# A change to a kernel

A Trainium2 kernel in raw Bass. Each change is traced through the code before it is run; then its result is given, and at the end why.

## The inputs

From the reference program:

~~~python
D_MODEL = 1024
BATCH = 1
SEQ = 256
DEPTH = 1
CHUNK = 64
Q_BLOCK = 128
MIX_WIDTH = D_MODEL
POOL_WIDTH = MIX_WIDTH // 2
POOL_WINDOWS = (2, 4, 8, 16)
POOL_GROUPS = len(POOL_WINDOWS)
POOL_GROUP_DIM = POOL_WIDTH // POOL_GROUPS
ATTN_WIDTH = MIX_WIDTH - POOL_WIDTH
DIFF_HEAD_DIM = 64
V_HEAD_DIM = 2 * DIFF_HEAD_DIM
N_DIFF_HEADS = ATTN_WIDTH // V_HEAD_DIM
IN_WIDTH = POOL_WIDTH + 3 * ATTN_WIDTH
D_FF = 2816
CONV_WIDTH = 3
ROPE_THETA = 10000.0
EPS = 1e-6
D_MIX = 2 * D_MODEL
SSD_WIDTH = D_MIX // 2
SSD_HEAD_DIM = 64
SSD_HEADS = SSD_WIDTH // SSD_HEAD_DIM
SSD_GROUPS = 2
SSD_STATE = 128
SSD_CONV = 4
SSD_XBC = SSD_WIDTH + 2 * SSD_GROUPS * SSD_STATE
ML_WIDTH = D_MIX - SSD_WIDTH
ML_HEADS = 8
ML_HEAD_DIM = ML_WIDTH // ML_HEADS
ML_CONV = 4
IN_COLS = (SSD_WIDTH + SSD_XBC + SSD_HEADS) + (4 * ML_WIDTH + 2 * ML_HEADS)
MOE_GROUPS = 4
EXPERTS_PER_GROUP = 8
N_EXPERTS = MOE_GROUPS * EXPERTS_PER_GROUP
TOP_K = 2
D_EXPERT = D_MODEL // 2
STAB_INIT = -1e30
def setup_inputs(seed=0):
    out = dict(first_inputs(seed))
    for name, value in second_inputs(seed + 1).items():
        if name != "x":
            out[name + "_2"] = value
    return out
def setup_inputs(seed=0):
    import zlib
    import numpy as np
    out = dict(_drawn_inputs(seed))
    spreads = {}
    factors = {'lambda_k2': 4.926,
     'conv_b': 2.695,
     'ml_conv_b_2': 3.43,
     'ml_i_bias_2': 64.0,
     'ml_norm_w_2': 12.517,
     'router_e_b_2': 24.151,
     'norm_f_w_2': 8.023,
     'lambda_q1': 3.803,
     'ssd_conv_b_2': 4.544,
     'ssd_norm_w_2': 4.34,
     'norm2_w_2': 3.085,
     'router_g_b_2': 5.183}
    for name, (base, spread) in spreads.items():
        noise = np.random.default_rng([zlib.crc32(name.encode()), seed]).standard_normal(out[name].shape)
        drawn = base * np.exp(spread * noise) if base else spread * noise
        out[name] = __import__('jax').numpy.asarray(drawn.astype(out[name].dtype))
    for name, factor in factors.items():
        out[name] = (out[name] * factor).astype(out[name].dtype)
    return out
~~~

## The kernel

This version passes the check below. Parts that the changes do not touch are left out, as marked.

~~~python
from contextlib import ExitStack
import numpy as np
import concourse.bass as bass
from concourse import mybir
P = 128
T = 2
S = 256
D = 1024
ALU = mybir.AluOpType
ACT = mybir.ActivationFunctionType
F32 = mybir.dt.float32
F32R = mybir.dt.float32r
I32 = mybir.dt.int32
AX = mybir.AxisListType.X
EPS = 1e-6
# ... lines 16 to 53 left out
def constants():
# ... lines 55 to 77 left out
    pool = np.zeros((P, 4, 384), np.float32)
    t = np.arange(S)
    for g, w in enumerate((2, 4, 8, 16)):
# ... lines 81 to 84 left out
    return c, pool.reshape(P, 1536)
# ... lines 86 to 89 left out
HALF_C = ((0, 128), (128, 384))
def numbered(names):
    return {n: i + 1 for i, n in enumerate(names)}
COL = numbered([(s, j) for s in ("mix", "attn", "ffn", "n1", "ssd0", "ssd1", "ml0", "ml1", "n2")
                for j in range(4 if s in ("mix", "ffn", "n1", "n2") else 2)])
# ... lines 95 to 102 stand in the diff
P_ROUTE = numbered(["counts", "gates"])
HROW = numbered(["mix", "ffn", "n1", "n2"])
TOK0 = numbered(["q", "k", "v", "p", "z0", "z1", "v0", "v1", "o0", "o1", "wm0", "wm1", "we0", "we1"])
MLS = [4, 5, 4, 5, 4, 5, 4, 4]
# ... lines 107 to 110 left out
FT0 = numbered([("up", g) for g in range(NG)] + [("xbc", c) for c in range(6)]
               + [(n, c) for c in range(4) for n in ("mq", "mk")])
CVT = numbered([("xbc", c, f) for c in range(6) for f in range(2)]
               + [(n, c, f) for c in range(4) for n in ("mq", "mk") for f in range(2)])
def piece_list():
    names = [(n, kh) for n in ("q", "k", "v", "p") for kh in range(2)]
    names += [("wo", c, kh) for kh in range(2) for c in range(2)]
# ... lines 118 to 130 left out
PI = {n: i for i, n in enumerate(PIECES)}
# ... lines 132 to 160 left out
        self.sem, self.n = sem, 0
    def up(self):
        self.n += 1
        return self.sem
def bc(ap, *shape):
    return ap.broadcast_to(list(shape))
def build(nc, a, out):
    ctx = ExitStack()
    with ctx:
        def sb(name, *shape, dt=F32):
            return ctx.enter_context(nc.sbuf_tensor(name, [P, *shape], dt))
        def sem(name):
            return ctx.enter_context(nc.semaphore("s_" + name))
        raw = [sb(f"raw{i}", PC) for i in range(RAW)]
        WH = [sb(f"WH{i}", PC, dt=F32R) for i in range(HL)]
        WL = [sb(f"WL{i}", PC, dt=F32R) for i in range(HL)]
        HTH, HTL = sb("HTH", 8, S, dt=F32R), sb("HTL", 8, S, dt=F32R)
        MXH, MXL = sb("MXH", 8, S, dt=F32R), sb("MXL", 8, S, dt=F32R)
        wsh, wsl = sb("wsh", 288, dt=F32R), sb("wsl", 288, dt=F32R)
        cn = sb("cn", NCN)
        pt = sb("pt", NPT)
        br = sb("br", NBR)
        X = sb("X", T, D)
# ... lines 184 to 190 stand in the diff
        def big(at, *shape):
            n = int(np.prod(shape))
            v = BIG[:, at:at + n]
            if len(shape) == 2:
# ... lines 195 to 201 left out
            return pt[:, PT[name] + i:PT[name] + i + n]
        def brow(name, n):
            return br[:, BR[name]:BR[name] + n]
        smat = [2]
# ... lines 206 to 212 stand in the diff
        lm = small(6)
        mx, nm, sums, rc, cc, esq = small(4), small(8), small(16), small(2), small(2), small(8)
        os_, orr = small(8), small(8)
        G = small(64).rearrange("p (t c) -> p t c", t=T)
        LE = small(64).rearrange("p (t c) -> p t c", t=T)
        DTv, AL = (small(n).rearrange("p (t c) -> p t c", t=T) for n in (32, 48))
# ... lines 219 to 225 stand in the diff
        ZZ, XBCT, XS, VV = big(0, T, D), big(2048, 12, S), big(5120, T, D), big(7168, T, D)
        pool_a = BIG[:, 9216:10752]
        pool_w = BIG[:, 10752:11264].rearrange("p (g c) -> p g c", g=4)
        ang, kk, kc = (XBCT[:, 0, 64 * i:64 * i + 64].rearrange("p (t f) -> p t f", t=T) for i in range(3))
        sin, cos = (XBCT[:, 1, 64 * i:64 * i + 64].rearrange("p (t f) -> p t f", t=T) for i in range(2))
        QKR = ZZ
        RT8 = XS.rearrange("p t (i s) -> p (t i) s", s=S)
# ... lines 233 to 239 left out
        CB = TMP[:, :, 0:384]
# ... lines 241 to 245 left out
        EE = [big(9216 + 768 + 384 * i, 384) for i in range(3)]
        OG = XBCT[:, 0:8, :].rearrange("p (t a) b -> p t (a b)", t=T)
# ... lines 248 to 250 left out
        YM = XS
# ... lines 252 to 278 left out
        YACC = [big(8 * NS + 512 * NT * i, NT, 512) for i in range(2)]
# ... lines 280 to 289 left out
        def heads4(v, t, g):
            return v[:, t, g * 512:(g + 1) * 512].rearrange("p (h c) -> p h c", h=4)
# ... lines 292 to 302 left out
        p_used, p_cols, p_tok0, p_rt, p_score, p_pmean, p_pmix, p_prob, p_av, p_ft0, p_sp, p_spT, p_cb, p_xsT, p_cum = (
            sem("p_" + n) for n in ("used", "cols", "tok0", "rt", "score", "pmean", "pmix", "prob", "av", "ft0", "sp",
                                    "spT", "cb", "xsT", "cum"))
        p_seg, p_y, p_mld, p_mls, p_mlT, p_mlv, p_route, p_gat, p_selT, p_hidT, p_back = (
# ... lines 307 to 310 left out
        a_cvi, a_cvs, a_cth, a_whs, a_sptv, a_ln, a_aexp, a_zs, a_xsc, a_sege, a_vv, a_og, a_gsq, a_emx, a_stc, a_ogt, \
            a_nexp, a_csq, a_cum = (sem("a_" + n) for n in ("cvi", "cvs", "cth", "whs", "sptv", "ln", "aexp", "zs", "xsc",
                                                     "sege", "vv", "og", "gsq", "emx", "stc", "ogt", "nexp", "csq", "cum"))
        a_route, a_xst, a_selT, a_xch, a_sg, a_hih, a_tmpc, a_yh = (
            sem("a_" + n) for n in ("route", "xst", "selT", "xch", "sg", "hih", "tmpc", "yh"))
        v_wl, v_ms, v_h0, v_coll, v_ang, v_ropm, v_rope, v_lam, v_nm, v_rec, v_sm, v_pml, v_ors, v_on, \
# ... lines 317 to 328 stand in the diff
            def load_piece(i, src):
                if i >= RAW:
                    if is_whole(i - RAW):
                        e.wait_ge(p_used, i - RAW + 1)
# ... lines 333 to 339 left out
            for t in range(T):
                e.dma_start(X[:, t, :], a["x"][t * P:(t + 1) * P, :]).then_inc(d_x[t], 16)
# ... lines 342 to 344 left out
            e.dma_start(sm[:, 0:2].bitcast(I32), a["positions"]).then_inc(d_pos, 16)
# ... lines 346 to 349 left out
            e.dma_start(gb, a["norm_final_g"].partition_broadcast(P)).then_inc(d_gb, 16)
# ... lines 351 to 353 left out
            e.wait_ge(p_cols, COL["ml1", 1])
            e.dma_start(iota, a["iota"].partition_broadcast(P)).then_inc(d_iota, 16)
            e.wait_ge(a_sq, SQ["n2", 1])
            e.dma_start(wr_raw, a["wrt"]).then_inc(d_wrt, 16)
            e.wait_ge(v_route, V_ROUTE["h2l"])
            e.dma_start(gbf, a["norm_f_w_2"].partition_broadcast(P)).then_inc(d_gbf, 16)
# ... lines 360 to 389 left out
            for t in range(T):
                e.wait_ge(v_fo, t + 1)
                e.dma_start(out[t * P:(t + 1) * P, :], X[:, t, :]).then_inc(d_out, 16)
            e.wait_ge(d_out, 16 * T)
        def scalar(e):
            own = Count(own_a)
            def split(i):
                if i >= HL:
                    e.wait_ge(p_used, i - HL + 1 if not is_whole(i - HL) else i - 2 * HL + 1)
                e.wait_ge(d_raw[i % RAW], 16 * (i // RAW + 1))
                e.activation(WH[i % HL][:, :], raw[i % RAW][:, :], ACT.Copy).then_inc(a_wh, 1)
            def squares(name, sem_x, x0):
                for t in range(T):
# ... lines 403 to 405 left out
                    e.activation(cvf, X[:, t, :], ACT.Square, accum_out=ss[:, t:t + 1]).then_inc(a_sq, 1)
            def row1(name):
                e.wait_ge(g_rstd, RSTD[name, 1])
                e.activation(H[:, 1, :], X[:, 1, :], ACT.Copy, scale=rs[:, 1:2]).then_inc(a_h1, 1)
# ... lines 410 to 416 left out
            def evac(name, t, piece):
                if t == 0:
                    e.wait_ge(p_tok0, TOK0[name])
                else:
                    e.wait_ge(p_used, piece + 1)
            e.dma_start(br[:, :], a["br"].partition_broadcast(P)).then_inc(d_br, 16)
# ... lines 423 to 498 left out
            for t in range(T):
                e.activation(sqv[t], bank[t][:, :], ACT.Square).then_inc(a_osq, 1)
# ... lines 501 to 508 left out
            for g in range(NG + 1):
                if g < NG:
                    split(PI["gate", g] + 2)
                    split(PI["val", g] + 2)
                    for f in range(2):
# ... lines 514 to 529 left out
                        e.activation(MXH[:, 2 * (g % 2) + f, :], ub[:, 1, :], ACT.Copy).then_inc(a_uph, 1)
# ... lines 531 to 537 left out
            def conv(kind, c, banks, between=None):
                cw, cb, n = (("ssd_conv_w_2", "ssd_conv_b_2", 12) if kind == "xbc"
                             else ("ml_conv_w_2", "ml_conv_b_2", 16))
                for f in range(2):
# ... lines 542 to 546 left out
                    elif kind != "xbc" and k > 14:
                        e.wait_ge(v_qk, k - 14)
# ... lines 549 to 560 left out
                    e.wait_ge(v_cvt, k)
# ... lines 562 to 565 left out
            for c in range(6):
                if c == 3:
                    e.wait_ge(d_wsm, 16)
                    e.activation(wsh[:, 0:256], ws_raw, ACT.Copy).then_inc(a_whs, 1)
                if c == 5:
                    e.wait_ge(p_sp, 1)
                    e.activation(TMP[0:32, 0, 0:256], bank[0][0:32, 0:256], ACT.Copy).then_inc(a_sptv, 1)
                conv("xbc", c, (6, 7) if c % 2 else (4, 5))
            e.wait_ge(v_lem, 1)
# ... lines 575 to 578 left out
            def z_job(c):
                for kh in range(2):
                    split(PI[f"z{c}", kh] + 2)
                for t in range(T):
                    evac(f"z{c}", t, PI[f"z{c}", 1])
                    e.activation(ZZ[:, t, c * 512:(c + 1) * 512], bank[6 + t][:, :], ACT.Silu).then_inc(a_zs, 1)
            z_job(0)
            for t in range(T):
                for b in range(2):
                    e.wait_ge(p_xsT, 2 * t + b + 1)
                    e.activation(XS[:, t, b * 512:(b + 1) * 512], bank[4 + b][:, :], ACT.Copy).then_inc(a_xsc, 1)
            e.wait_ge(p_cb, 2)
            e.wait_ge(d_cn2, 16)
            e.activation(esel, cn[0:48, CN["esel"]:CN["esel"] + 24], ACT.Copy).then_inc(a_cum, 1)
            e.activation(ident_r, ident, ACT.Copy).then_inc(a_cum, 1)
            e.activation(neg_r, const("neg", 384), ACT.Copy).then_inc(a_cum, 1)
            e.wait_ge(p_cum, P_CUM["turned"])
            e.activation(rowsT, bank[1][0:48, 0:256], ACT.Copy).then_inc(a_cum, 1)
            z_job(1)
            def gated_squares(g):
                for t in range(T):
                    k = 2 * g + t
                    e.wait_ge(v_gz, k + 1)
                    if k > 1:
                        e.wait_ge(a_gsq, k - 1)
# ... lines 604 to 629 stand in the diff
                e.wait_ge(p_mld, h + 1)
                if h == 0:
                    e.wait_ge(v_cum, V_CUM["nmx"])
                if h > 1:
                    e.wait_ge(p_mlT, h - 1)
                for t, (c0, c1) in enumerate(HALF_C):
                    e.activation(DD[h % 2][:, c0:c1], bank[4 + h % 2][:, c0:c1], ACT.Exp,
                                 bias=nmx[:, t, h:h + 1]).then_inc(a_emx, 1)
            def ml_turned(h):
                e.wait_ge(p_mlT, h + 1)
# ... lines 640 to 650 stand in the diff
            ml_exp(0)
            for h in range(8):
                if h < 7:
                    ml_exp(h + 1)
# ... lines 655 to 657 left out
                    split(PI["wm0", h - 6] + 2)
                    ml_turned(h)
                if h == 0:
                    e.activation(nmt, nmt, ACT.Exp).then_inc(a_nexp, 1)
# ... lines 662 to 673 stand in the diff
            split(PI["we", 1, 0] + 2)
            squares("n2", (v_xa, v_xa), (7, 8))
            row1("n2")
            columns("n2", "norm2_w_2", 0, (4, 5, 6, 7), HTH)
            e.wait_ge(d_wrt, 16)
            e.activation(wsh[:, 0:288], wr_raw, ACT.Copy).then_inc(a_whs, 1)
            e.wait_ge(v_h0, HROW["n2"])
            e.wait_ge(a_h1, HROW["n2"])
            e.activation(H2H, H[:, :, :], ACT.Copy).then_inc(a_route, 1)
            e.wait_ge(p_sp, 2)
            e.activation(TMP[0:36, 1, 0:256], bank[4][0:36, 0:256], ACT.Copy).then_inc(a_sptv, 1)
# ... lines 685 to 701 left out
            for j in range(3):
                n = min(4, 2 * NT - 4 * j)
                e.wait_ge(p_selT, j + 1)
                e.activation(SELT[:, 2 * j:2 * j + n // 2, :].rearrange("p a b -> p (a b)"),
                             bank[(7, 4, 5)[j]][:, 0:128 * n], ACT.Copy).then_inc(a_selT, 1)
            def turn_hidden(u):
# ... lines 708 to 710 left out
                e.activation(HIH[u % 2], bank[TBK][:, 0:256].rearrange("p (k c) -> p k c", k=2),
                             ACT.Copy).then_inc(a_hih, 1)
                e.activation(TMP[:, u % 2, 0:256], bank[TBK][:, 256:512], ACT.Copy).then_inc(a_tmpc, 1)
            def unit(u):
# ... lines 715 to 720 left out
                for i in range(2):
                    xs4 = XST[i].rearrange("p k (t c) -> p k t c", t=NT)
                    e.activation(XCH[u % 2][:, 4 * i:4 * i + 4, :].unsqueeze(2), xs4[:, :, bass.ds(tile[u], 1), :],
                                 ACT.Copy).then_inc(a_xch, 1)
# ... lines 725 to 762 left out
            for j in range(NT):
                for hf in range(2):
                    i = 2 * j + hf
                    e.activation(WH[i // 4][:, (i % 4) * 512:(i % 4 + 1) * 512], YACC[hf][:, j, :],
                                 ACT.Copy).then_inc(a_yh, 1)
            squares("out", (v_xadd, v_xadd), (10, 12))
        def vector(e):
            own = Count(own_v)
            def split(i):
                e.wait_ge(a_wh, splits_before(i) + 1)
                r, h, l = raw[i % RAW][:, :], WH[i % HL], WL[i % HL]
                e.tensor_tensor(l[:, :], r, h[:, :].bitcast(F32), ALU.subtract).then_inc(v_wl, 1)
            def mean_eps(dst, src, n):
                return e.tensor_scalar(dst, src, 1.0 / n, EPS, ALU.mult, ALU.add)
# ... lines 777 to 791 left out
            def evac(name, t, piece):
                if t == 0:
                    e.wait_ge(p_tok0, TOK0[name])
                else:
                    e.wait_ge(p_used, piece + 1)
# ... lines 797 to 912 left out
            sv = sums.rearrange("p (h c) -> p c h", c=4)[:, 0:2, :]
# ... lines 914 to 940 left out
            for g in range(NG + 1):
                if g < NG:
                    split(PI["gate", g] + 2)
                    split(PI["val", g] + 2)
                    for f in range(2):
# ... lines 946 to 962 left out
                        e.tensor_tensor(MXL[:, 2 * (g % 2) + f, :], ub[:, 1, :],
                                        MXH[:, 2 * (g % 2) + f, :].bitcast(F32), ALU.subtract).then_inc(v_mxl, 1)
# ... lines 965 to 968 left out
            for t in range(T):
                e.wait_ge(a_sq, SQ["fin", t])
                mean_eps(rs[:, t:t + 1], ss[:, t:t + 1], D).then_inc(v_ms, 1)
            e.wait_ge(d_gb, 16)
            for t in range(T):
                e.wait_ge(g_rstd, RSTD["fin", t])
# ... lines 975 to 979 left out
            def conv(kind, c, banks):
                cw, n = ("ssd_conv_w_2", 12) if kind == "xbc" else ("ml_conv_w_2", 16)
                for f in range(2):
# ... lines 983 to 987 left out
                    for tap, sh in ((2, 1), (1, 2), (0, 3)):
# ... lines 989 to 994 left out
                        else:
                            m.then_inc(v_cvt, 1)
                    if f:
                        split(PI[kind, c] + 2)
                    if kind != "xbc":
# ... lines 1000 to 1002 left out
                        e.scalar_tensor_tensor(out=dst, in0=u2, scalar=1.0, in1=u, op0=ALU.add,
                                               op1=ALU.mult).then_inc(v_qk, 1)
            for c in range(6):
                if c == 3:
                    e.wait_ge(a_whs, 1)
                    e.tensor_tensor(wsl[:, 0:256], ws_raw, wsh[:, 0:256].bitcast(F32),
                                    ALU.subtract).then_inc(v_wsl, 1)
                conv("xbc", c, (6, 7) if c % 2 else (4, 5))
            e.wait_ge(p_spT, 1)
            for t in range(T):
                e.tensor_tensor(G[:, t, :], bank[1][:, t * 64:t * 64 + 32], brow("ssd_dt_bias_2", 32),
                                ALU.add).then_inc(v_gv, 1)
            e.wait_ge(v_gv, 2)
            e.scalar_tensor_tensor(out=LE, in0=G, scalar=-1.0, in1=G, op0=ALU.mult, op1=ALU.max).then_inc(v_lem, 1)
            e.wait_ge(a_ln, 1)
            e.scalar_tensor_tensor(out=DTv, in0=G[:, :, 0:16], scalar=0.0, in1=LE[:, :, 0:16], op0=ALU.max,
                                   op1=ALU.add).then_inc(own.up(), 1)
            e.scalar_tensor_tensor(out=LF, in0=G[:, :, 24:32], scalar=0.0, in1=LE[:, :, 24:32], op0=ALU.min,
                                   op1=ALU.subtract).then_inc(v_lf, 1)
# ... lines 1022 to 1024 left out
            e.tensor_tensor(ADT, DTv, bc(AV.unsqueeze(1), P, T, 16), ALU.mult).then_inc(v_adt, 1)
            for kh in range(2):
                split(PI["z0", kh] + 2)
            for g in range(2):
                e.wait_ge(p_cb, g + 1)
                e.tensor_tensor(CB[:, g, :], bank[4 + g][:, 0:384], ux, ALU.mult).then_inc(v_cbv, 1)
# ... lines 1031 to 1033 left out
            e.tensor_scalar(csn, CS[:, :, 0:16], -1.0, None, ALU.mult).then_inc(v_cum, 1)
            e.tensor_tensor(rv, IG, CS[:, :, 16:24], ALU.subtract).then_inc(own.up(), 1)
# ... lines 1036 to 1039 left out
            e.tensor_tensor(RWr[:, :, 16:32], CS[:, :, 0:16], RW[:, :, 0:16], ALU.subtract)
            e.wait_ge(own.sem, own.n)
            e.tensor_tensor(RWr[:, :, 40:48], rv, RW[:, :, 32:40], ALU.subtract).then_inc(v_cum, 1)
            e.wait_ge(a_xsc, 4)
            for t in range(T):
                e.tensor_tensor(XDT[:, t, :].rearrange("p (h c) -> p h c", h=16),
                                XS[:, t, :].rearrange("p (h c) -> p h c", h=16),
                                bc(DTv[:, t, :].unsqueeze(2), P, 16, 64), ALU.mult).then_inc(v_xd, 1)
            split(PI["z1", 0] + 2)
            e.wait_ge(p_cum, P_CUM["turned"])
# ... lines 1050 to 1065 stand in the diff
                e.wait_ge(g_rstd, RSTD[f"ssd{g}"])
                for t in range(T):
                    yv = XS[:, t, g * 512:(g + 1) * 512]
                    e.tensor_scalar(yv, yv, grs[:, 2 * g + t:2 * g + t + 1], None, ALU.mult).then_inc(v_gn, 1)
# ... lines 1070 to 1077 stand in the diff
                        e.wait_ge(p_y, h - 2)
# ... lines 1079 to 1103 stand in the diff
                e.wait_ge(p_mls, h + 1)
                e.wait_ge(a_emx, 2 * h + 2)
                for t, (c0, c1) in enumerate(HALF_C):
                    m = e.tensor_tensor_reduce(DDi[:, c0:c1], bank[MLS[h]][:, c0:c1], DDi[:, c0:c1], KS, 0.0, ALU.mult,
                                               ALU.add, den[:, t, h:h + 1])
                    if t:
                        m.then_inc(v_sv, 1)
            def x_add(name, t, w, c, piece):
# ... lines 1112 to 1164 stand in the diff
            for h in range(8):
                ml_sums(h)
                if h < 6:
# ... lines 1168 to 1193 stand in the diff
            for c in range(2):
                for t in range(T):
                    x_add(f"we{c}", t, 4 + 2 * c + t, c, PI["we", c, 1])
            row0("n2")
            columns("n2", "norm2_w_2", 0, (4, 5, 6, 7), HTH, HTL)
            e.wait_ge(a_whs, 2)
            e.tensor_tensor(wsl[:, 0:288], wr_raw, wsh[:, 0:288].bitcast(F32), ALU.subtract).then_inc(v_wsl, 1)
            e.wait_ge(a_route, A_ROUTE["h2h"])
            e.tensor_tensor(H2L, H[:, :, :], H2H.bitcast(F32), ALU.subtract).then_inc(v_route, 1)
            e.wait_ge(p_spT, 2)
            e.wait_ge(v_route, V_ROUTE["h2l"])
            for t in range(T):
                e.tensor_tensor(L[:, t, :], bank[5][:, t * 64:t * 64 + 36], brow("router_g_b_2", 36),
                                ALU.add).then_inc(own.up(), 1)
            def bt(v, n):
                return bc(v.unsqueeze(2), P, T, n)
            def after():
                e.wait_ge(own.sem, own.n)
            def top1(vals, n, iot, mval, onehot):
                eq, idx = (topq, topi) if n == 32 else (topq[:, :, 0:n], topi)
                after()
                e.reduce_max(mval, vals, AX).then_inc(own.up(), 1)
# ... lines 1216 to 1218 left out
                e.scalar_tensor_tensor(out=eq, in0=eq, scalar=-100.0, in1=bc(iot.unsqueeze(1), P, T, n),
                                       op0=ALU.mult, op1=ALU.add).then_inc(own.up(), 1)
                after()
                e.tensor_reduce(idx[:, :, 0], eq, AX, ALU.min).then_inc(own.up(), 1)
# ... lines 1223 to 1225 left out
            e.tensor_tensor(ge2, L[:, :, 0:4], bt(gmx, 4), ALU.subtract).then_inc(v_route, 1)
            after()
            e.tensor_scalar(goh, goh, 1.0, 1e30, ALU.subtract, ALU.mult).then_inc(own.up(), 1)
            after()
            for t in range(T):
                e.tensor_tensor(el[:, t, :].rearrange("p (g c) -> p g c", g=4),
                                L[:, t, 4:36].rearrange("p (g c) -> p g c", g=4),
                                bc(goh[:, t, :].unsqueeze(2), P, 4, 8), ALU.add).then_inc(own.up(), 1)
            top1(el, 32, const("iota", 32, 4), m1_, oh1)
            after()
            e.scalar_tensor_tensor(out=el, in0=oh1, scalar=-2e30, in1=el, op0=ALU.mult,
                                   op1=ALU.add).then_inc(own.up(), 1)
            top1(el, 32, const("iota", 32, 4), m2_, oh2)
            after()
            e.tensor_tensor(MM, oh1, oh2, ALU.add).then_inc(v_route, 1)
# ... lines 1241 to 1243 left out
            e.tensor_tensor_scan(inc, ones[:, 0:32], cnt, 0.0, ALU.mult, ALU.add).then_inc(own.up(), 1)
            after()
            e.tensor_tensor(off, inc, cnt, ALU.subtract).then_inc(own.up(), 1)
            e.tensor_scalar(fits, cnt, 128.0, None, ALU.is_le).then_inc(own.up(), 1)
            e.memset(pad, 0.0).then_inc(own.up(), 1)
            for b in range(1, NT):
# ... lines 1250 to 1260 left out
                e.reduce_sum(pad[:, 0:1], t1, AX).then_inc(own.up(), 1)
# ... lines 1262 to 1267 left out
                e.tensor_tensor(pad[:, 2:3], pad[:, 2:3], pad[:, 0:1], ALU.add).then_inc(own.up(), 1)
# ... lines 1269 to 1271 left out
                e.tensor_tensor(OI, OI, bc(t1.unsqueeze(1), P, 2, 32), ALU.subtract).then_inc(own.up(), 1)
# ... lines 1273 to 1287 left out
            e.tensor_tensor_scan(US, bc(ones[:, 0:1], P, 32 * NT), FLf, 0.0, ALU.mult, ALU.add).then_inc(own.up(), 1)
# ... lines 1289 to 1291 left out
            for i, code in enumerate(("ecode", "tcode")):
# ... lines 1293 to 1295 left out
                e.reduce_sum(TB[:, i:i + 1], FLf, AX).then_inc(own.up(), 1)
# ... lines 1297 to 1360 left out
            def gather_y(u):
                for hf in range(2):
                    yv = YACC[hf][:, bass.ds(tile[u], 1), :]
                    if u:
                        e.wait_ge(v_yg, 2 * u - 1 + hf)
                    e.tensor_tensor(yv, bank[YB[hf]][:, :].unsqueeze(1), yv, ALU.add).then_inc(v_yg, 1)
            def turn_hidden(u):
# ... lines 1368 to 1370 left out
                e.tensor_tensor(HIL[u % 2], bank[TBK][:, 0:256].rearrange("p (k c) -> p k c", k=2),
                                HIH[u % 2].bitcast(F32), ALU.subtract).then_inc(v_hil, 1)
# ... lines 1373 to 1428 left out
            e.wait_ge(g_yz, 2)
# ... lines 1430 to 1434 left out
            for j in range(NT):
                for hf in range(2):
# ... lines 1437 to 1439 left out
                    e.tensor_tensor(l, YACC[hf][:, j, :], h.bitcast(F32), ALU.subtract).then_inc(v_yl, 1)
            e.wait_ge(p_back, 1)
            add_to_x((0, 1, 2, 3))
            for t in range(T):
                e.wait_ge(a_sq, SQ["out", t])
                mean_eps(rs[:, t:t + 1], ss[:, t:t + 1], D).then_inc(v_ms, 1)
            e.wait_ge(d_gbf, 16)
            for t in range(T):
                e.wait_ge(g_rstd, RSTD["out", t])
                e.scalar_tensor_tensor(out=X[:, t, :], in0=X[:, t, :], scalar=rs[:, t:t + 1], in1=gbf, op0=ALU.mult,
                                       op1=ALU.mult).then_inc(v_fo, 1)
        def gpsimd(e):
            def power(v, k):
                e.wait_ge(v_ms, k)
                e.tensor_tensor(v, v, const("mh", v.shape[1]), ALU.pow).then_inc(g_rstd, 1)
            def row_powers(name):
                for t in range(T):
                    power(rs[:, t:t + 1], RSTD[name, t])
            e.wait_ge(d_cn, 16)
            row_powers("mix")
            for t in range(T):
                power(orr[:, 4 * t:4 * t + 4], RSTD["attn", t])
            row_powers("ffn")
            row_powers("fin")
            row_powers("n1")
            e.wait_ge(v_xd, 2)
# ... lines 1466 to 1477 stand in the diff
                e.memset(v, 0.0).then_inc(g_yz, 1)
            row_powers("out")
        def tensor(e):
            def three(out_, ah, al, bh, bl, start, stop):
# ... lines 1482 to 1484 left out
            def warm(n, w):
                for _ in range(n):
# ... lines 1487 to 1510 left out
            def tok_half(lh, ll, i, kh, banks, free=(), tok0=False, cols=None, ready=None, between=None):
                wh, wl = piece(i, 4)
                for t in range(T):
                    if free:
                        e.wait_ge(free[t][0], free[t][1])
                    for k in range(4):
                        if t == 0:
                            col_ready(cols, 4 * kh + k)
                        if ready and t == 0:
                            e.wait_ge(*ready[k])
                        ts = slice(t * 128, (t + 1) * 128)
                        p = three(bank[banks[t]][:, :], lh[:, 4 * kh + k, ts], ll[:, 4 * kh + k, ts], wh[:, k, :],
                                  wl[:, k, :], kh == 0 and k == 0, kh == 1 and k == 3)
                    if t:
                        p.then_inc(p_used, 1)
                    elif tok0:
                        p.then_inc(p_tok0, 1)
                    if t == 0 and between:
                        between()
# ... lines 1530 to 1632 left out
            e.wait_ge(v_coll, COL["attn", 1])
# ... lines 1634 to 1659 left out
            def small_proj(n, k):
                h, l = (v[:, 0:8 * n].rearrange("p (k n) -> p k n", k=8) for v in (wsh, wsl))
                e.wait_ge(v_wsl, k)
# ... lines 1663 to 1689 left out
            e.wait_ge(v_lf, 1)
            e.wait_ge(v_adt, 1)
# ... lines 1692 to 1695 left out
            def turn_rows():
                e.wait_ge(v_cum, V_CUM["rows"])
# ... lines 1698 to 1702 left out
            def turn_max():
                e.wait_ge(v_cum, V_CUM["max"])
# ... lines 1705 to 1707 left out
            for t in range(T):
                for b in range(2):
                    if t:
                        e.wait_ge(a_xsc, b + 1)
                    else:
                        e.wait_ge(v_cbv, b + 1)
# ... lines 1714 to 1718 left out
            tok_half(HTH, HTL, PI["z1", 1], 1, (6, 7), tok0=True, between=turn_max)
# ... lines 1720 to 1722 left out
            def ssd_seg(h):
                if h < 2:
                    e.wait_ge(a_xsc, 3 + h)
                else:
                    e.wait_ge(v_mn, h - 1)
                e.matmul(bank[4 + h % 2][:, 0:256], row_of(h), rowsT, start=True, stop=True).then_inc(p_seg, 1)
            def ssd_y(h):
                hb, hc, ee = h // 8, (h % 8) * 64, EE[h % 3]
                xd0, xd1 = XDT[:, 0, h * 64:(h + 1) * 64], XDT[:, 1, h * 64:(h + 1) * 64]
                e.wait_ge(v_ww, h + 1)
                e.matmul(bank[hb][:, hc:hc + 64], ee[:, 0:128], xd0, start=True, stop=True)
                e.matmul(bank[2 + hb][:, hc:hc + 64], ee[:, 128:256], xd0, start=True, stop=False)
                e.matmul(bank[2 + hb][:, hc:hc + 64], ee[:, 256:384], xd1, start=False, stop=True).then_inc(p_y, 1)
# ... lines 1736 to 1751 stand in the diff
                    e.wait_ge(v_mn, 15 + h)
                else:
                    e.wait_ge(v_sv, h - 1)
                e.matmul(b[:, 0:384], ident_r, neg_r, start=True, stop=False)
                e.matmul(b[:, 0:128], row_of(16 + h), rowsT[:, 0:128], start=False, stop=False)
                e.matmul(b[:, 128:384], row_of(16 + h), rowsT, start=False, stop=True).then_inc(p_mld, 1)
            def ml_s(h):
# ... lines 1759 to 1762 left out
                elif h == 7:
                    e.wait_ge(v_sv, 7)
                else:
                    e.wait_ge(a_stc, h)
                e.wait_ge(v_qk, 4 * (h // 2) + 4)
                e.matmul(b[:, 0:128], q[:, 0:128], k[:, 0:128], start=True, stop=True)
                e.matmul(b[:, 128:384], q[:, 128:256], k, start=True, stop=True).then_inc(p_mls, 1)
            def ml_y(h):
# ... lines 1771 to 1774 left out
                e.wait_ge(v_sv, h + 1)
                for j in range(3):
                    m = e.transpose(bank[MLY[h]][:, j * 128:(j + 1) * 128], DD[h % 2][:, j * 128:(j + 1) * 128],
                                    ident)
                m.then_inc(p_mlT, 1)
            def ml_v(h):
# ... lines 1781 to 1786 stand in the diff
            def conv(kind, c, free, between=None):
                feature_tiles(PI[kind, c], (6, 7), 0, free, True, between)
            def cvt_free(kind, c):
                k = CVT[kind, c, 0]
                return (v_cvt, k - 2), (v_cvt, k - 1)
            conv("mq", 0, ((a_og, 3), (a_og, 4)))
            columns(XS[:, :, 512:1024], (0, 2), ((v_gn, 3), (v_gn, 4)),
                    ((v_coll, COL["ssd0", 0]), (v_coll, COL["ssd0", 1])))
# ... lines 1795 to 1802 left out
            e.wait_ge(v_coll, COL["ssd1", 1])
            for h in range(8):
# ... lines 1805 to 1807 left out
                else:
                    k = CVT["mk", 3, 0]
                    tok_half(MXH, MXL, PI["wm0", h - 6], h - 6, (6, 7), () if h > 6 else ((v_cvt, k), (v_cvt, k + 1)),
                             tok0=h > 6, between=lambda: next_head(h))
# ... lines 1812 to 1816 left out
            e.wait_ge(v_coll, COL["ml0", 1])
# ... lines 1818 to 1820 left out
            e.wait_ge(v_coll, COL["ml1", 1])
# ... lines 1822 to 1976 left out
~~~

## The check

Each version is built for the chip and then run in the instruction-level simulator with its race detector on. The run must end, and the outputs must be finite and agree with the reference within bounds. A version can fail by a data race, a semaphore race, a deadlock, NaN or inf, wrong values, a read of memory that it has not written, or a refusal by the build. The simulator fills memory that was never written with NaN and refuses most reads of bytes that still belong to an earlier tile.

## Change 1, to the kernel above

~~~diff
--- before.py
+++ after.py
@@ -95,8 +95,8 @@
 P_CUM = numbered(["sums", "turned", "max"])
 V_CUM = numbered(["bias", "rows", "max", "nmx"])
 A_CUM = numbered(["sel", "ident", "neg", "rows"])
-RSTD = numbered([(s, t) for s in ("mix", "attn", "ffn", "fin", "n1") for t in range(T)] + ["ssd0", "ssd1"]
-                + [(s, t) for s in ("ml0", "ml1", "n2", "out") for t in range(T)])
+RSTD = numbered([(s, t) for s in ("mix", "attn", "ffn", "fin", "n1") for t in range(T)]
+                + ["ssd0", "ssd1", "ml0", "ml1"] + [(s, t) for s in ("n2", "out") for t in range(T)])
 SQ = numbered([(s, t) for s in ("mix", "ffn", "fin", "n1", "n2", "out") for t in range(T)])
 V_ROUTE = numbered(["h2l", "ge2", "mm", "units", "dm", "gates"])
 A_ROUTE = numbered(["h2h", "ge2", "dm"])
@@ -184,7 +184,7 @@
         H = sb("H", T, D)
         TMP = sb("TMP", 2, 512)
         CV = sb("CV", 4, S)
-        sm = sb("sm", 400)
+        sm = sb("sm", 416)
         RND = sb("RND", 792, dt=F32R)
         BIG = sb("BIG", 11264)
         bank = [ctx.enter_context(nc.psum_tensor(f"bank{i}", [P, 512], F32)) for i in range(8)]
@@ -206,7 +206,7 @@
         def small(n):
             v = sm[:, smat[0]:smat[0] + n]
             smat[0] += n
-            assert smat[0] <= 400
+            assert smat[0] <= 416
             return v
         ss, rs = small(2), small(2)
         posf = small(2)
@@ -219,7 +219,7 @@
         AV, ADT, LF = small(16), AL[:, :, 0:16], AL[:, :, 16:24]
         gss, grs = small(4), small(4)
         nmt, nmx, den = (small(16).rearrange("p (t h) -> p t h", t=T) for _ in range(3))
-        mu, va = (small(16).rearrange("p (b h) -> p b h", b=4) for _ in range(2))
+        vmean, dsq, va = (small(16).rearrange("p (g t h) -> p g t h", g=2, t=T) for _ in range(3))
         TBI = small(4).bitcast(I32)
         gs = [small(1) for _ in range(2)]
         IG = G[:, :, 16:24]
@@ -317,12 +317,12 @@
             v_xadd, v_upg, v_upt, v_upm, v_mxl, v_fx = (
                 sem("v_" + n) for n in ("wl", "ms", "h0", "coll", "ang", "ropm", "rope", "lam", "nm", "rec",
                                         "sm", "pml", "ors", "on", "xadd", "upg", "upt", "upm", "mxl", "fx"))
-        v_cvt, v_qk, v_wsl, v_gv, v_lem, v_lf, v_adt, v_cbv, v_xd, v_ww, v_gz, v_gn, v_cum, v_mn, v_sv, v_ymd, v_cen, \
+        v_cvt, v_qk, v_wsl, v_gv, v_lem, v_lf, v_adt, v_cbv, v_xd, v_ww, v_gz, v_gn, v_cum, v_mn, v_sv, \
             v_gh, v_xa = (sem("v_" + n) for n in ("cvt", "qk", "wsl", "gv", "lem", "lf", "adt", "cbv", "xd", "ww",
-                                                  "gz", "gn", "cum", "mn", "sv", "ymd", "cen", "gh", "xa"))
+                                                  "gz", "gn", "cum", "mn", "sv", "gh", "xa"))
         v_route, v_sel, v_xst, v_gm, v_xc, v_gs, v_hid, v_hil, v_yg, v_yl, v_fo = (
             sem("v_" + n) for n in ("route", "sel", "xst", "gm", "xc", "gs", "hid", "hil", "yg", "yl", "fo"))
-        g_rstd, g_xsd, g_yz = (sem("g_" + n) for n in ("rstd", "xsd", "yz"))
+        g_rstd, g_xsd, g_vm, g_vc, g_yz = (sem("g_" + n) for n in ("rstd", "xsd", "vm", "vc", "yz"))
         own_v, own_a = (sem("own_" + n) for n in "va")
         s_join = sem("join")
         def sync(e):
@@ -604,26 +604,25 @@
                     e.activation(cvf[:, t * 512:(t + 1) * 512], XS[:, t, g * 512:(g + 1) * 512], ACT.Square,
                                  accum_out=gss[:, k:k + 1]).then_inc(a_gsq, 1)
             fill = [(n, kh) for n in ("v0", "v1", "o0", "o1") for kh in range(2)]
-            for h in range(17):
-                if h < 16:
+            for pair, (n, kh) in enumerate(fill):
+                for h in (2 * pair, 2 * pair + 1):
                     e.wait_ge(v_mn, h + 1)
                     e.activation(EE[h % 3], EE[h % 3], ACT.Exp).then_inc(a_sege, 1)
-                if h % 2 == 0 and h < 16:
-                    n, kh = fill[h // 2]
-                    split(PI[n, kh] + 2)
-                    if kh:
-                        c = int(n[1])
-                        for t in range(T):
-                            evac(n, t, PI[n, 1])
-                            if n[0] == "v":
-                                e.activation(VV[:, t, c * 512:(c + 1) * 512], bank[6 + t][:, :],
-                                             ACT.Copy).then_inc(a_vv, 1)
-                            else:
-                                e.activation(OG[:, t, c * 512:(c + 1) * 512], bank[6 + t][:, :],
-                                             ACT.Copy).then_inc(a_og, 1)
-                if h == 9:
+                split(PI[n, kh] + 2)
+                c = int(n[1])
+                for t in range(T if kh else 0):
+                    evac(n, t, PI[n, 1])
+                    if n[0] == "v":
+                        for i in range(4):
+                            m = e.activation(VV[:, t, (4 * c + i) * 128:(4 * c + i + 1) * 128],
+                                             bank[6 + t][:, i * 128:(i + 1) * 128], ACT.Copy,
+                                             accum_out=vmean[:, c, t, i:i + 1])
+                        m.then_inc(a_vv, 1)
+                    else:
+                        e.activation(OG[:, t, c * 512:(c + 1) * 512], bank[6 + t][:, :], ACT.Copy).then_inc(a_og, 1)
+                if pair == 5:
                     gated_squares(0)
-                elif h == 13:
+                elif pair == 7:
                     columns("ssd0", "ssd_norm_w_2", 0, (0, 2), MXH[:, 0:4, :])
             gated_squares(1)
             def ml_exp(h):
@@ -640,11 +639,10 @@
                 if h > 1:
                     e.wait_ge(p_mlv, h - 1)
                 e.activation(ST[h % 2], bank[MLY[h]][:, 0:384], ACT.Copy).then_inc(a_stc, 1)
-            def centre_squares(g):
+            def value_squares(g):
+                e.wait_ge(p_mlv, 4 * g + 4)
                 for t in range(T):
-                    e.wait_ge(v_cen, 2 * g + t + 1)
-                    e.activation(TMP[:, t, :].rearrange("p (h c) -> p h c", h=4), heads4(YM, t, g),
-                                 ACT.Square).then_inc(a_csq, 1)
+                    e.activation(TMP[:, t, :], bank[2 * t + g][:, :], ACT.Square).then_inc(a_csq, 1)
             conv("mq", 0, (6, 7))
             columns("ssd1", "ssd_norm_w_2", 4, (0, 2), MXH[:, 4:8, :])
             conv("mk", 0, (6, 7))
@@ -662,12 +660,12 @@
                 elif h == 3:
                     e.wait_ge(a_og, 4)
                     e.activation(OG, OG, ACT.Tanh, scale=0.5).then_inc(a_ogt, 1)
-                elif h == 5:
-                    centre_squares(0)
+                elif h == 4:
+                    value_squares(0)
                 elif h == 6:
                     columns("ml0", "ml_norm_w_2", 0, (0, 2), HTH[:, 0:4, :])
+            value_squares(1)
             split(PI["wm1", 0] + 2)
-            centre_squares(1)
             split(PI["wm1", 1] + 2)
             split(PI["we", 0, 0] + 2)
             columns("ml1", "ml_norm_w_2", 4, (0, 2), HTH[:, 4:8, :])
@@ -1050,16 +1048,15 @@
             e.tensor_tensor_scan(cmax, bc(ones[0:8, 0:1], 8, 256), bank[2][0:8, 0:256], -3.0e38, ALU.mult,
                                  ALU.max).then_inc(v_cum, 1)
             split(PI["z1", 1] + 2)
-            def gated(g):
+            def gated(g, t):
                 e.wait_ge(p_y, 8 * g + 8)
                 if g == 0:
                     e.wait_ge(g_xsd, 2)
                     e.wait_ge(a_zs, 4)
-                for t in range(T):
-                    yv, zv = XS[:, t, g * 512:(g + 1) * 512], ZZ[:, t, g * 512:(g + 1) * 512]
-                    e.tensor_tensor(yv, bank[2 * t + g][:, :], yv, ALU.add).then_inc(own.up(), 1)
-                    e.wait_ge(own.sem, own.n)
-                    e.tensor_tensor(yv, yv, zv, ALU.mult).then_inc(v_gz, 1)
+                yv, zv = XS[:, t, g * 512:(g + 1) * 512], ZZ[:, t, g * 512:(g + 1) * 512]
+                e.tensor_tensor(yv, bank[2 * t + g][:, :], yv, ALU.add).then_inc(own.up(), 1)
+                e.wait_ge(own.sem, own.n)
+                e.tensor_tensor(yv, yv, zv, ALU.mult).then_inc(v_gz, 1)
             def group_norm(g):
                 e.wait_ge(a_gsq, 2 * g + 2)
                 mean_eps(grs[:, 2 * g:2 * g + 2], gss[:, 2 * g:2 * g + 2], 512).then_inc(v_ms, 1)
@@ -1070,8 +1067,8 @@
             fill = [(n, kh) for n in ("v0", "v1", "o0", "o1") for kh in range(2)]
             e.wait_ge(v_cbv, 2)
             e.wait_ge(v_cum, V_CUM["bias"])
-            for h in range(17):
-                if h < 16:
+            for pair in range(8):
+                for h in (2 * pair, 2 * pair + 1):
                     ee, b = EE[h % 3], bank[4 + h % 2]
                     e.wait_ge(p_seg, h + 1)
                     if h > 2:
@@ -1079,25 +1076,25 @@
                     e.tensor_scalar(ee[:, 0:256], b[:, 0:256], csn[:, 0, h:h + 1], 0.0, ALU.add, ALU.min)
                     e.tensor_scalar(ee[:, 256:384], b[:, 128:256], csn[:, 1, h:h + 1], 0.0, ALU.add,
                                     ALU.min).then_inc(v_mn, 1)
-                if h:
-                    ee = EE[(h - 1) % 3]
-                    e.wait_ge(a_sege, h)
-                    e.tensor_tensor(ee, ee, CB[:, (h - 1) // 8, :], ALU.mult).then_inc(v_ww, 1)
-                if h % 2 == 0 and h < 16:
-                    split(PI[fill[h // 2]] + 2)
-                if h == 2:
+                split(PI[fill[pair]] + 2)
+                for h in (2 * pair, 2 * pair + 1):
+                    ee = EE[h % 3]
+                    e.wait_ge(a_sege, h + 1)
+                    e.tensor_tensor(ee, ee, CB[:, h // 8, :], ALU.mult).then_inc(v_ww, 1)
+                if pair == 1:
                     e.wait_ge(p_cum, P_CUM["max"])
                     e.tensor_scalar(nmx, bank[3][:, 0:16].rearrange("p (t c) -> p t c", t=T), -1.0, None,
                                     ALU.mult).then_inc(own.up(), 1)
                     e.wait_ge(own.sem, own.n)
                     e.tensor_tensor(nmt, nmx, CS[:, :, 16:24], ALU.subtract).then_inc(v_cum, 1)
-                if h == 9:
-                    gated(0)
-                elif h == 11:
+                if pair in (4, 5):
+                    gated(0, pair - 4)
+                elif pair == 6:
                     group_norm(0)
-                elif h == 13:
+                elif pair == 7:
                     columns("ssd0", "ssd_norm_w_2", 0, (0, 2), MXH[:, 0:4, :], MXL[:, 0:4, :])
-            gated(1)
+            for t in range(T):
+                gated(1, t)
             group_norm(1)
             def ml_sums(h):
                 DDi = DD[h % 2]
@@ -1112,53 +1109,34 @@
                 xv = X[:, t, c * 512:(c + 1) * 512]
                 evac(name, t, piece)
                 e.tensor_tensor(xv, bank[w][:, :], xv, ALU.add).then_inc(v_xa, 1)
-            def divide(g):
-                d4, n4 = den[:, :, 4 * g:4 * g + 4], nmt[:, :, 4 * g:4 * g + 4]
+            def head_scales(g):
+                d4 = den[:, :, 4 * g:4 * g + 4]
                 e.wait_ge(v_sv, 4 * g + 4)
                 e.scalar_tensor_tensor(out=d4, in0=d4, scalar=-1.0, in1=d4, op0=ALU.mult,
                                        op1=ALU.max).then_inc(own.up(), 1)
                 e.wait_ge(own.sem, own.n)
                 e.wait_ge(a_nexp, 1)
-                e.tensor_tensor(d4, d4, n4, ALU.max).then_inc(own.up(), 1)
+                e.tensor_tensor(d4, d4, nmt[:, :, 4 * g:4 * g + 4], ALU.max).then_inc(own.up(), 1)
                 e.wait_ge(own.sem, own.n)
-                e.reciprocal(d4, d4).then_inc(own.up(), 1)
+                e.tensor_tensor(dsq[:, g], d4, d4, ALU.mult).then_inc(own.up(), 1)
                 e.wait_ge(own.sem, own.n)
+                e.tensor_scalar(dsq[:, g], dsq[:, g], 4 * EPS, 1e-37, ALU.mult, ALU.max).then_inc(own.up(), 1)
                 e.wait_ge(p_mlv, 4 * g + 4)
+                e.wait_ge(a_ogt, 1)
                 for t in range(T):
-                    e.tensor_tensor(heads4(YM, t, g), bank[2 * t + g][:, :].rearrange("p (h c) -> p h c", h=4),
-                                    bc(d4[:, t, :].unsqueeze(2), P, 4, 128), ALU.mult).then_inc(v_ymd, 1)
-                for t in range(T):
-                    e.wait_ge(v_ymd, 2 * g + t + 1)
-                    e.reduce_sum(mu[:, 2 * t + g, :], heads4(YM, t, g), AX).then_inc(own.up(), 1)
-                for t in range(T):
-                    b = 2 * t + g
-                    e.wait_ge(own.sem, own.n - 1)
-                    e.tensor_scalar(mu[:, b, :], mu[:, b, :], 1.0 / 128, None, ALU.mult).then_inc(own.up(), 1)
-            def centre(g, after):
+                    e.wait_ge(a_csq, 2 * g + t + 1)
+                    e.scalar_tensor_tensor(out=YM[:, t, g * 512:(g + 1) * 512], in0=OG[:, t, g * 512:(g + 1) * 512],
+                                           scalar=1.0, in1=bank[2 * t + g][:, :], op0=ALU.add,
+                                           op1=ALU.mult).then_inc(own.up(), 1)
+                e.reduce_sum(va[:, g], TMP[:, :, :].rearrange("p t (h c) -> p t h c", h=4), AX).then_inc(own.up(), 1)
+                e.wait_ge(own.sem, own.n)
+                e.scalar_tensor_tensor(out=va[:, g], in0=va[:, g], scalar=4.0 / 128, in1=dsq[:, g], op0=ALU.mult,
+                                       op1=ALU.add).then_inc(v_ms, 1)
+            def scale_heads(g):
+                e.wait_ge(g_rstd, RSTD[f"ml{g}"])
                 for t in range(T):
                     yv = heads4(YM, t, g)
-                    if t == 0:
-                        e.wait_ge(own.sem, after)
-                    e.tensor_tensor(yv, yv, bc(mu[:, 2 * t + g, :].unsqueeze(2), P, 4, 128),
-                                    ALU.subtract).then_inc(v_cen, 1)
-                for t in range(T):
-                    b = 2 * t + g
-                    e.wait_ge(a_csq, 2 * g + t + 1)
-                    e.reduce_sum(va[:, b, :], TMP[:, t, :].rearrange("p (h c) -> p h c", h=4),
-                                 AX).then_inc(own.up(), 1)
-                    e.wait_ge(own.sem, own.n)
-                    mean_eps(va[:, b, :], va[:, b, :], 128).then_inc(v_ms, 1)
-            def gate_heads(g):
-                for t in range(T):
-                    yv, ov = heads4(YM, t, g), heads4(OG, t, g)
-                    e.wait_ge(g_rstd, RSTD[f"ml{g}", t])
-                    e.tensor_tensor(yv, yv, ov, ALU.mult).then_inc(own.up(), 1)
-                for t in range(T):
-                    yv = heads4(YM, t, g)
-                    e.wait_ge(own.sem, own.n - 1 + t)
-                    e.scalar_tensor_tensor(out=yv, in0=yv, scalar=0.5,
-                                           in1=bc(va[:, 2 * t + g, :].unsqueeze(2), P, 4, 128), op0=ALU.mult,
-                                           op1=ALU.mult).then_inc(v_gh, 1)
+                    e.tensor_tensor(yv, yv, bc(va[:, g, t, :].unsqueeze(2), P, 4, 128), ALU.mult).then_inc(v_gh, 1)
             conv("mq", 0, (6, 7))
             columns("ssd1", "ssd_norm_w_2", 4, (0, 2), MXH[:, 4:8, :], MXL[:, 4:8, :])
             conv("mk", 0, (6, 7))
@@ -1168,26 +1146,20 @@
                     conv("mk" if h % 2 else "mq", h // 2 + 1, (6, 7))
                 else:
                     split(PI["wm0", h - 6] + 2)
-                if h == 3:
-                    e.wait_ge(a_ogt, 1)
-                    e.tensor_scalar(OG, OG, 1.0, None, ALU.add).then_inc(own.up(), 1)
-                elif h == 4:
-                    divide(0)
-                    mu_done = own.n
+                if h == 4:
+                    head_scales(0)
                 elif h == 5:
-                    centre(0, mu_done)
+                    scale_heads(0)
                 elif h == 6:
-                    gate_heads(0)
                     columns("ml0", "ml_norm_w_2", 0, (0, 2), HTH[:, 0:4, :], HTL[:, 0:4, :])
             for t in range(T):
                 x_add("wm0", t, 6 + t, 0, PI["wm0", 1])
             split(PI["wm1", 0] + 2)
-            divide(1)
-            centre(1, own.n)
+            head_scales(1)
             split(PI["wm1", 1] + 2)
+            scale_heads(1)
             for t in range(T):
                 x_add("wm1", t, 6 + t, 1, PI["wm1", 1])
-            gate_heads(1)
             split(PI["we", 0, 0] + 2)
             columns("ml1", "ml_norm_w_2", 4, (0, 2), HTH[:, 4:8, :], HTL[:, 4:8, :])
             split(PI["we", 1, 0] + 2)
@@ -1466,12 +1438,17 @@
             for t in range(T):
                 xs = XS[:, t, :].rearrange("p (h c) -> p h c", h=16)
                 e.tensor_tensor(xs, xs, bc(brow("ssd_d_2", 16).unsqueeze(2), P, 16, 64), ALU.mult).then_inc(g_xsd, 1)
+            for c in range(2):
+                e.wait_ge(a_vv, 2 * c + 2)
+                e.tensor_scalar(vmean[:, c], vmean[:, c], -1.0 / 128, None, ALU.mult).then_inc(g_vm, 1)
+                e.wait_ge(g_vm, c + 1)
+                for t in range(T):
+                    vv = heads4(VV, t, c)
+                    e.tensor_tensor(vv, vv, bc(vmean[:, c, t, :].unsqueeze(2), P, 4, 128), ALU.add).then_inc(g_vc, 1)
             power(grs[:, 0:2], RSTD["ssd0"])
             power(grs[:, 2:4], RSTD["ssd1"])
-            for t in range(T):
-                power(va[:, 2 * t, :], RSTD["ml0", t])
-            for t in range(T):
-                power(va[:, 2 * t + 1, :], RSTD["ml1", t])
+            for g in range(2):
+                power(va[:, g].rearrange("p t h -> p (t h)"), RSTD[f"ml{g}"])
             row_powers("n2")
             e.wait_ge(p_cols, COL["ml1", 1])
             for v in YACC:
@@ -1736,16 +1713,14 @@
             fill = [(n, kh) for n in ("v0", "v1", "o0", "o1") for kh in range(2)]
             fill_free = {"v0": ((a_zs, 3), (a_zs, 4)), "v1": ((a_vv, 1), (a_vv, 2)), "o0": ((a_vv, 3), (a_vv, 4)),
                          "o1": ((a_og, 1), (a_og, 2))}
-            for h in range(17):
-                if h < 16:
-                    ssd_seg(h)
-                if h % 2 == 0 and h < 16:
-                    n, kh = fill[h // 2]
-                    tok_half(HTH, HTL, PI[n, kh], kh, (6, 7), () if kh else fill_free[n], tok0=kh)
-                if h:
-                    ssd_y(h - 1)
-                if h == 13:
+            for pair, (n, kh) in enumerate(fill):
+                ssd_seg(2 * pair)
+                ssd_seg(2 * pair + 1)
+                tok_half(HTH, HTL, PI[n, kh], kh, (6, 7), () if kh else fill_free[n], tok0=kh)
+                if pair == 7:
                     columns(XS[:, :, 0:512], (0, 2), ((v_gn, 1), (v_gn, 2)))
+                ssd_y(2 * pair)
+                ssd_y(2 * pair + 1)
             def ml_d(h):
                 b = bank[4 + h % 2]
                 if h < 2:
@@ -1781,6 +1756,7 @@
                 s_, hb, hc = ST[h % 2], h // 4, (h % 4) * 128
                 v0, v1 = VV[:, 0, h * 128:(h + 1) * 128], VV[:, 1, h * 128:(h + 1) * 128]
                 e.wait_ge(a_stc, h + 1)
+                e.wait_ge(g_vc, 2 * hb + 2)
                 e.matmul(bank[hb][:, hc:hc + 128], s_[:, 0:128], v0, start=True, stop=True)
                 e.matmul(bank[2 + hb][:, hc:hc + 128], s_[:, 128:256], v0, start=True, stop=False)
                 e.matmul(bank[2 + hb][:, hc:hc + 128], s_[:, 256:384], v1, start=False, stop=True).then_inc(p_mlv, 1)
~~~

### Trace

1. The diff, hunk by hunk.
- RSTD: `"ml0"`, `"ml1"` become one entry each.
- `sm` 400 to 416 words; `mu` goes, `vmean` and `dsq` come, `va` becomes (g t h).
- Semaphores: `v_ymd`, `v_cen` go; `g_vm`, `g_vc` come.
- Scalar: SSD heads run in pairs; V evacuation is split per head with `accum_out`; `value_squares` reads PSUM into TMP.
- Vector: paired SSD loop, `gated(g, t)`, `head_scales` and `scale_heads` replace `divide`, `centre`, `gate_heads`; OG+1 goes.
- Gpsimd: centres VV; one 8-wide power per group.
- Tensor: paired loop; `ml_v` waits on `g_vc`.

2. Counts. RSTD: five pairs make 10, ssd0 = 11, ssd1 = 12, ml0 = 13, ml1 = 14, n2 = 15, 16, out = 17, 18. On `v_ms`, `head_scales` increments once per group, so 13 and 14 match, and gpsimd issues the powers in that order. Semaphores net to zero. Three 16-word buffers replace two: 16 words more, and the assert moves by 16. SBUF grows 64 bytes per partition; the full total cannot be formed from the printed lines.

3. Can the paired SSD loops deadlock? Tensor pair 0: seg(0), seg(1) wait for `a_xsc` 3, 4; then `tok_half`; then y(0) needs `v_ww` 1. Vector pair 0 does two `v_mn`, a split, then `v_ww` after `a_sege` 1, 2. Scalar issues both exps before its split. No cycle.
Pair 1: seg(3) needs `v_mn` 2; vector h=3 needs `p_y` 1, given by y(0) in pair 0.
Pair 4: h=9 needs `p_y` 7, given by y(6) in pair 3.
Pair 7: h=15 needs `p_y` 13, given by y(12) in pair 6. EE[h%3] is thus rewritten only after y(h-3), and `e.wait_ge(a_sege, h + 1)` precedes each multiply.

4. Pair 7 on tensor waits for `v_gn` 1, 2 before y(14). Vector gives them in pair 6 through `group_norm(0)`, which needs `a_gsq` 2 and `g_rstd` 11. Scalar runs `gated_squares(0)` in pair 5, on `v_gz` 1 and 2 from vector pairs 4 and 5. `gated(0, 0)` needs `p_y` 8, from pair 3. Gpsimd reaches the ssd0 power after `a_vv` 4, which scalar gives in pair 3. All are earlier. The columns write banks 0 and 2, whose group 0 results were read by `gated(0, .)`, while y(14) writes banks 1 and 3. The bank 3 read for `nmx` in pair 1 precedes `v_ww` 9, on which y(8) waits.

5. V path. Per (c, t) four ACTIVATEs write VV slices and `vmean[:, c, t, i:i+1]`; only the last increments `a_vv`. Does that cover the first three? The Trainium skill's PSUM page calls the ScalarE queue strict FIFO and says engine-attached updates fire on completion, so the fourth increment follows the others. `a_vv` is 2 after c=0 and 4 after c=1, matching `2 * c + 2`. Gpsimd scales `vmean`, waits `g_vm` c+1, adds to VV, and reaches `g_vc` 2 then 4. `ml_v` waits `2 * hb + 2`: heads 0 to 3 see 2, heads 4 to 7 see 4. Gpsimd touches only SBUF here.

6. Is centring V valid? The numerator is linear in V, so subtracting each row's mean over 128 columns centres every output head. With centred numerator u and denominator d, u/d over sqrt(mean u²/d² + EPS) equals u over sqrt(mean u² + EPS d²). The half in the sigmoid is absorbed by 4: `4.0 / 128` and `4 * EPS`. `(OG + 1) * bank` then multiplies by `va` to the power -0.5. The algebra agrees. The 1e-37 floor keeps the power off zero.

7. Could d² overflow? `nmt` becomes exp of the negative stabilizer, so that needs a stabilizer below about -44. The `ml_i_bias_2` factor of 64 applies to a draw that is not printed. Nothing printed shows such a value.

8. `value_squares(0)` at scalar h=4 waits `p_mlv` 4, after `ml_turned(4)`. `ml_v(3)` needs `a_stc` 4 and `g_vc` 2, both already given. Vector's `head_scales(0)` at h=4 waits `a_csq` 1, 2; scalar's h=4 needs only vector's `ml_sums(4)` and `conv`, which stand before it. `a_ogt` comes at scalar h=3. No cycle in the printed lines; the tensor head loop is partly left out.

9. PSUM banks: scalar squares bank `2 * t + g`, and vector reads that bank only after `a_csq` 2g+t+1. While vector reads bank g, scalar may read bank 2+g, another bank. The stt has one PSUM input. The `ml0` columns, on banks 0 and 2, come after `v_gh` in the visible pattern for ssd; their exact wait line is left out.

10. TMP reuse: can `value_squares(1)` overwrite TMP before group 0's `reduce_sum`? `p_mlv` 8 follows `ml_y(7)`, which waits `v_sv` 8, and that increment comes from `ml_sums(7)`, behind the reduce on vector's strict FIFO. The older CB readers in TMP end with `v_ww` 16, which precedes y(15) and hence any `p_mlv`.

11. Vector's own hazards: the d4 steps each wait `own.n`. The YM writes, the dsq floor and `reduce_sum` all increment `own`, and the wait before the `va` stt covers all of them. `scale_heads` waits `g_rstd` 13 or 14, which follows that `v_ms`. `v_gh` reaches 2, then 4, as before.

12. The tail: scalar waits `p_mlv` 8 before `split(PI["wm1", 0] + 2)`. That split is for a piece two ahead, so head 7's value product should not need it. Vector's `x_add("wm0")` precedes its split and needs only wm0. Gpsimd's ml1 power precedes n2. `scale_heads(1)` moved ahead of `x_add("wm1")`, and needs nothing from wm1.

13. The new 8-wide operand: `power(va[:, g].rearrange(...))` reads `const("mh", 8)`, where the printed calls reached 4 at most. The width of `mh` is in left-out lines; a narrower one would give wrong values. `va[:, g]` is eight contiguous words, so the view itself is legal.

14. Weighing: no printed line shows a race, a cycle or a wrong formula. The riskiest new access is gpsimd's in-place write to VV before `ml_v`, closed by `e.wait_ge(g_vc, 2 * hb + 2)`. The residual doubts are the `mh` width and the squared denominator's range. The forecast is a pass.

Verdict before the run: it passes the check (chance of passing: 80 in 100).

### Result

The version passed the check. It also gave the right result on a Trainium2 chip.

## Why change 1 passed

A near version failed with a data race:

~~~text
PsumBankConflict: PSUM bank conflict (core 0): DVE READ(bank0) and the earlier Activation READ(bank0) both use PSUM bank 0, partitions 0-31, and nothing orders them: the earlier instruction is Activation instruction #382 and engine DVE is only synchronized with Activation instructions through #381.
Prior Instruction I-2382 : ACT Activation wait:S[s_p_mlv]>=4 out=[dt.float32@TMP_set:[[1024, 128], [1, 512]]] in=[dt.float32@bank0_set:[[512, 128], [1, 512]], 0, 1, 0] func=ActivationFunctionType.Square  update:S[s_a_csq]++1
[cut]
~~~

From that version to this one:

~~~diff
--- before.py
+++ after.py
@@ -1125,8 +1125,8 @@
                 e.wait_ge(a_ogt, 1)
                 for t in range(T):
+                    e.wait_ge(a_csq, 2 * g + t + 1)
                     e.scalar_tensor_tensor(out=YM[:, t, g * 512:(g + 1) * 512], in0=OG[:, t, g * 512:(g + 1) * 512],
                                            scalar=1.0, in1=bank[2 * t + g][:, :], op0=ALU.add,
                                            op1=ALU.mult).then_inc(own.up(), 1)
-                e.wait_ge(a_csq, 2 * g + 2)
                 e.reduce_sum(va[:, g], TMP[:, :, :].rearrange("p t (h c) -> p t h c", h=4), AX).then_inc(own.up(), 1)
                 e.wait_ge(own.sem, own.n)
~~~

The change could most easily break where two engines read the same PSUM bank. After `p_mlv` 4, Scalar squares `bank[2 * t + g]` into TMP, while Vector's new `scalar_tensor_tensor` reads that bank to form YM. Both engines wait on tensor's `p_mlv`, which does not order them against each other, and Vector's `a_ogt` wait covers only an earlier Scalar instruction. `e.wait_ge(a_csq, 2 * g + t + 1)` does, for each t, since `a_csq` rises once per square.

In the near version the only `a_csq` wait, `e.wait_ge(a_csq, 2 * g + 2)`, stood after the two reads. It protected the TMP sum but not the bank. The message names DVE READ and Activation READ of bank 0. Its prior instruction waits for `s_p_mlv` 4 and updates `s_a_csq`, so it is the g=0, t=0 square.

With the wait moved, t=0 needs `a_csq` 1, and t=1 needs 2, so Scalar may read bank 2 while Vector reads bank 0. The later sum is still covered, because the t=1 wait reaches 2g+2.

The deciding rule comes from the Trainium skill's PSUM page: two engines on one bank and quadrant collide, reads against reads included. The message agrees. The near version on a chip: not run.

The trace in hindsight. Step 9 decided it: the square of bank `2 * t + g` is ordered before Vector's read by `a_csq` 2g+t+1, the pair the near version left open. Step 14 instead named the VV write as riskiest; `g_vc` closes it, but the near run failed at the bank. The pass settles step 13's doubt about the width of `mh` and step 7's range doubt for these inputs only. Steps 8, 9 and 13 rested partly on left-out lines, and said so.

To carry over. When a change makes a second engine read a PSUM bank, check that the two reads are ordered by a wait placed before the bank read itself, not merely before the use of the first engine's result.
